# A change to a kernel

A Trainium2 kernel in Tile for eight cores. Each change is traced through the code before it is run; then its result is given, and at the end why.

## The inputs

From the reference program:

~~~python
D_MODEL = 1024
BATCH = 1
SEQ = 1024
DEPTH = 1
N_HEADS = 8
HEAD_DIM = 64
ATTN_WIDTH = N_HEADS * HEAD_DIM
CONV_WIDTH = D_MODEL // 2
CONV_K = 3
FFN_CONV_K = 3
D_FF = 2816
Q_BLOCK = 128
N_MOD = 6
RMS_EPS = 1e-6
NEG_INF = -1e30
IN_SPLITS = [CONV_WIDTH, CONV_WIDTH, CONV_WIDTH,
             ATTN_WIDTH, ATTN_WIDTH, ATTN_WIDTH,
             N_HEADS,
             D_MODEL, D_MODEL]
IN_WIDTH = sum(IN_SPLITS)
IN_OFFSETS = list(np.cumsum(IN_SPLITS)[:-1])
kernel_name = "hybrid_shortconv_fox_convffn_adaln"
_drawn_inputs = setup_float32
def setup_float32(seed: int = 0) -> dict:
    key = jax.random.key(0)
    ks = jax.random.split(key, 17)
    L = DEPTH
    def nrm(k, shape, s):
        return jax.random.normal(k, shape, jnp.float32) * s
    return {
        "x": nrm(ks[0], (BATCH, SEQ, D_MODEL), 1.0),
        "c": nrm(ks[1], (BATCH, D_MODEL), 1.0),
        "w_ada": nrm(ks[2], (L, D_MODEL, N_MOD * D_MODEL), 0.5 * D_MODEL ** -0.5),
        "b_ada": nrm(ks[3], (L, N_MOD * D_MODEL), 0.02),
        "norm1_g": 1.0 + nrm(ks[4], (L, D_MODEL), 0.02),
        "w_in": nrm(ks[5], (L, D_MODEL, IN_WIDTH), D_MODEL ** -0.5),
        "b_f": 3.0 + nrm(ks[6], (L, N_HEADS), 0.5),
        "conv_a_w": nrm(ks[7], (L, CONV_K, CONV_WIDTH), CONV_K ** -0.5),
        "q_norm_g": 1.0 + nrm(ks[8], (L, HEAD_DIM), 0.02),
        "k_norm_g": 1.0 + nrm(ks[9], (L, HEAD_DIM), 0.02),
        "w_branch_a": nrm(ks[10], (L, CONV_WIDTH, D_MODEL), CONV_WIDTH ** -0.5),
        "w_branch_b": nrm(ks[11], (L, ATTN_WIDTH, D_MODEL), ATTN_WIDTH ** -0.5),
        "w_out": nrm(ks[12], (L, D_MODEL, D_MODEL), D_MODEL ** -0.5),
        "norm2_g": 1.0 + nrm(ks[13], (L, D_MODEL), 0.02),
        "w_up": nrm(ks[14], (L, D_MODEL, 2 * D_FF), D_MODEL ** -0.5),
        "conv_ffn_w": nrm(ks[15], (L, FFN_CONV_K, 2 * D_FF), FFN_CONV_K ** -0.5),
        "w_down": nrm(ks[16], (L, D_FF, D_MODEL), D_FF ** -0.5),
    }
def setup_float32(seed=0):
    import zlib
    import numpy as np
    out = dict(_drawn_inputs(seed))
    spreads = {}
    factors = {'norm1_g': 7.598,
     'b_f': 35.102,
     'q_norm_g': 64.0,
     'k_norm_g': 64.0,
     'norm2_g': 64.0,
     'w_branch_b': 3.641}
    for name, (base, spread) in spreads.items():
        noise = np.random.default_rng([zlib.crc32(name.encode()), seed]).standard_normal(out[name].shape)
        drawn = base * np.exp(spread * noise) if base else spread * noise
        out[name] = __import__('jax').numpy.asarray(drawn.astype(out[name].dtype))
    for name, factor in factors.items():
        out[name] = (out[name] * factor).astype(out[name].dtype)
    return out
def setup_inputs():
    return {k: jnp.asarray(v).astype(jnp.bfloat16) for k, v in setup_float32(0).items()}
~~~

## The kernel

This version passes the check below.

~~~python
import concourse.bass as bass
import concourse.tile as tile
from concourse import mybir
from contextlib import ExitStack
F32 = mybir.dt.float32
BF = mybir.dt.bfloat16
ALU = mybir.AluOpType
ACTF = mybir.ActivationFunctionType
AX = mybir.AxisListType
ET = mybir.EngineType
GROUPS = [list(range(8))]
EPS = 1e-6
LNEXP = "natural_log_exp_and_others"
SILU = "silu_and_others"
EXPTANH = "exp_and_others"
def input_shard_spec():
    w8 = ("core_a", "core_b", "hbm")
    return {
        "c": (None, w8),
        "w_ada": (None, w8, None),
    }
def kernel(tc, ins, outs):
    nc = tc.nc
    ve, sc, gp, pe, sp = nc.vector, nc.scalar, nc.gpsimd, nc.tensor, nc.sync
    x, out = ins["x"], outs[0]
    pid_sp = sp.partition_id()
    pid_v = ve.partition_id()
    pid_g = gp.partition_id()
    with ExitStack() as es:
        es.enter_context(nc.allow_low_precision(reason="bf16 operands"))
        es.enter_context(nc.allow_non_contiguous_dma(reason="small params"))
        wp = es.enter_context(tc.sbuf_pool(name="wp", bufs=1))
        wk = es.enter_context(tc.sbuf_pool(name="wk", bufs=2))
        pp = es.enter_context(tc.psum_pool(name="pp", bufs=1))
        es.enter_context(tc.manual_schedule(engines={ET.PE, ET.Activation, ET.DVE, ET.SP, ET.Pool}))
        def ps1(name):
            return pp.tile([128, 512], F32, name=name, tag="ps1", bufs=8)
        def psb(name):
            return pp.tile([128, 8, 128], BF, name=name, tag="ps1", bufs=8)
        def sb(shape, dt, name, tag=None):
            return wp.tile(shape, dt, name=name, tag=tag or name)
        xg = sb([128, 8, 8, 128], BF, "xg")
        mg0 = sb([128, 8, 16], F32, "mg0")
        mg1 = sb([128, 8, 32], F32, "mg1")
        yar = sb([128, 4, 130], BF, "yar")
        ybr = sb([128, 4, 130], BF, "ybr")
        gr = sb([128, 2, 8, 130], BF, "gr")
        first = es.enter_context(ExitStack())
        cc = first.enter_context(tc.collective(
            replica_groups=GROUPS, sems=10, shared_outs=[t[:] for t in (xg, mg0, mg1, yar, ybr, gr)]))
        nsem = iter(range(10))
        def send(dst, src, **pat):
            s = cc.sems[next(nsem)]
            inc = cc.remote_dma_broadcast_einops(dst, src, remote_sem=s, **pat)
            cc.wait_inc(s, inc, acquire=[dst])
        loaded = []
        def load(dst, src, eng=None):
            if len(loaded) >= 3 and eng is None:
                gd = wk.tile([1, 2], BF, name="gd")
                sp.dma_start(out=gd[:], in_=loaded[-3])
            (eng or sp).dma_start(out=dst, in_=src)
            probe = dst
            while len(probe.shape) > 2:
                probe = probe[:, 0]
            loaded.append(probe[0:1, 0:2])
        def guard(src):
            gd = wk.tile([1, 2], src.dtype, name="gd0")
            sp.dma_start(out=gd[:, 0 : src.shape[1]], in_=src)
        c_sb = sb([128, 1], BF, "c_sb")
        sc.dma_start(out=c_sb[:], in_=ins["c"][0, :].rearrange("(p o) -> p o", o=1))
        wada0 = sb([128, 2048], BF, "wada0")
        sc.dma_start(out=wada0[:], in_=ins["w_ada"][0, :, 0:2048])
        sc.preload_act_table_set(LNEXP)
        xo = sb([128, 1024], BF, "xo", "kT")
        sp.dma_start(out=xo[:], in_=x[0, bass.ds(pid_sp * 128, 128), :])
        bfr = sb([128, 1], BF, "bfr")
        prmA = sb([56, 128], BF, "prmA")
        qkg = sb([128, 1], BF, "qkg")
        win = ins["w_in"][0].rearrange("(k p) e -> p k e", p=128)
        wq = sb([128, 8, 193], BF, "wq")
        def load_q(i, o):
            load(wq[:, :, 64 * i : 64 * i + 64], win[:, :, bass.ds(pid_sp * 64 + o, 64)])
        load_q(0, 1536)
        guard(wada0[0:1, 0:2])
        load_q(1, 2048)
        load_q(2, 2560)
        sp.dma_start(out=wq[:, :, 192:193], in_=win[:, :, bass.ds(pid_sp + 3072, 1)])
        hot = sb([128, 256], BF, "hot", "rb2")
        ve.memset(hot[:], 0.0)
        def warm(n):
            for _ in range(2 * n):
                p = ps1("warm")
                pe.matmul(p[:, 0:256], lhsT=hot[:, 0:128], rhs=hot[:], start=True, stop=True)
        warm(8)
        ident = sb([128, 128], BF, "ident")
        gp.memset(ident[:], 0.0)
        gp.affine_select(out=ident[:], in_=ident[:], compare_op=ALU.not_equal, fill=1.0, base=0,
                         pattern=[[-1, 128]], channel_multiplier=1)
        gp.dma_start(out=prmA[0:48, :], in_=ins["b_ada"][0].rearrange("(k p) -> k p", p=128))
        gp.dma_start(out=prmA[48:56, :], in_=ins["norm1_g"][0].rearrange("(k p) -> k p", p=128))
        gp.dma_start(out=qkg[0:64, :], in_=ins["q_norm_g"][0].rearrange("(p o) -> p o", o=1))
        gp.dma_start(out=qkg[64:128, :], in_=ins["k_norm_g"][0].rearrange("(p o) -> p o", o=1))
        gp.dma_start(out=bfr[:], in_=ins["b_f"][0:1, bass.ds(pid_g, 1)].to_broadcast([128, 1]))
        onesf = sb([128, 128], F32, "onesf")
        ve.memset(onesf[:], 1.0)
        meanb = sb([128, 128], BF, "meanb")
        ve.memset(meanb[:], 1.0 / 1024)
        blk = sb([128, 128], BF, "blk")
        ve.memset(blk[:], 0.0)
        ve.memset(blk[0:64, 0:64], 1.0 / 64)
        ve.memset(blk[64:128, 64:128], 1.0 / 64)
        epsc = sb([128, 1], F32, "epsc")
        ve.memset(epsc[:], EPS)
        vn = sb([128, 8, 65], BF, "vn")
        ve.memset(vn[:, :, 64:65], 1.0)
        f5 = sb([128, 8, 5], BF, "f5")
        ve.memset(f5[:, :, 0:2], 1.0)
        pre = sb([128, 9], F32, "pre")
        ve.memset(pre[:, 0:1], 0.0)
        cf = sb([128, 4], F32, "cf")
        ve.tensor_scalar(cf[:, 0:1], c_sb[:], -1.0, 80.0, ALU.mult, ALU.min)
        sc.activation(cf[:, 1:2], cf[:, 0:1], ACTF.Exp)
        ve.tensor_scalar(cf[:, 1:2], cf[:, 1:2], 1.0, None, ALU.add)
        ve.reciprocal(cf[:, 2:3], cf[:, 1:2])
        ve.tensor_tensor(cf[:, 3:4], cf[:, 2:3], c_sb[:], ALU.mult)
        chl = sb([128, 2], BF, "chl")
        ve.tensor_copy(chl[:, 0:1], cf[:, 3:4])
        ve.tensor_tensor(chl[:, 1:2], cf[:, 3:4], chl[:, 0:1], ALU.subtract)
        modT = sb([128, 48], F32, "modT")
        own0 = sb([128, 16], F32, "own0")
        own1 = sb([128, 32], F32, "own1")
        def mod_part(w, n, own):
            p = ps1("modp")
            for j in range(n):
                pe.matmul(p[:, 2 * j : 2 * j + 2], lhsT=w[:, 128 * j : 128 * j + 128], rhs=chl[:], start=True, stop=True)
            ve.tensor_reduce(out=own[:, 0:n], in_=p[:, 0 : 2 * n].rearrange("p (n t) -> p n t", t=2), axis=AX.X, op=ALU.add)
        mod_part(wada0, 16, own0)
        send(mg0[:], own0[:], repeat="R p f -> S p R f")
        xsq = sb([128, 1024], BF, "xsq", "qT")
        ssq = sb([128, 2], F32, "ssq")
        inv = sb([128, 2], F32, "inv")
        sc.activation(xsq[:, 0:512], xo[:, 0:512], ACTF.Square, accum_out=ssq[:, 0:1])
        ve.scalar_tensor_tensor(out=xsq[:, 512:1024], in0=xo[:, 512:1024], scalar=1.0, in1=xo[:, 512:1024],
                                op0=ALU.mult, op1=ALU.mult, accum_out=ssq[:, 1:2])
        warm(2)
        prmT = sb([128, 68], F32, "prmT")
        pt = psb("prmp")
        pe.transpose(pt[:, 0, 0:56], prmA[:], ident[0:56, 0:56])
        ve.tensor_tensor(inv[:, 0:1], ssq[:, 0:1], ssq[:, 1:2], ALU.add)
        ve.tensor_copy(prmT[:, 0:56], pt[:, 0, 0:56])
        sc.activation(inv[:, 1:2], inv[:, 0:1], ACTF.Ln, bias=epsc[:], scale=1.0 / 1024)
        sc.activation(inv[:, 1:2], inv[:, 1:2], ACTF.Exp, scale=-0.5)
        ve.tensor_reduce(out=modT[:, 0:16], in_=mg0[:].rearrange("p r n -> p n r"), axis=AX.X, op=ALU.add)
        ve.tensor_tensor(modT[:, 0:16], modT[:, 0:16], prmT[:, 0:16], ALU.add)
        a1 = sb([128, 8], F32, "a1")
        ve.scalar_tensor_tensor(out=a1[:], in0=modT[:, 8:16], scalar=1.0, in1=prmT[:, 48:56], op0=ALU.add, op1=ALU.mult)
        dg = sb([128, 2, 128], BF, "dg")
        ve.tensor_scalar(dg[:, 0, :], ident[:], inv[:, 1:2], None, ALU.mult)
        ve.scalar_tensor_tensor(out=dg[:, 1, :], in0=ident[:], scalar=inv[:, 1:2], in1=dg[:, 0, :],
                                op0=ALU.mult, op1=ALU.subtract)
        xh = sb([2, 1024], BF, "xh")
        sp.dma_start(out=xh[:], in_=x[0, bass.ds(((pid_sp + 7) % 8) * 128 + 126, 2), :])
        prmB = sb([55, 128], BF, "prmB")
        sp.dma_start(out=prmB[0:8, :], in_=ins["norm2_g"][0].rearrange("(k p) -> k p", p=128))
        for h in range(2):
            sp.dma_start(out=prmB[8:11, 64 * h : 64 * h + 64], in_=ins["conv_a_w"][0][:, bass.ds(pid_sp * 64, 64)])
        cfw = sb([44, 3, 128], BF, "cfw")
        ph = [ps1(f"ph{k}") for k in range(8)]
        for k in range(8):
            for t in range(2):
                pe.matmul(ph[k][:, 0:128], lhsT=xo[:, 128 * k : 128 * k + 128],
                          rhs=dg[:, t, :], start=t == 0, stop=t == 1)
        h1 = sb([128, 8, 128], BF, "h1", "sqk")
        for k in range(8):
            src = ph[k][:, 0:128]
            if k % 2:
                sc.activation(h1[:, k, :], src, ACTF.Identity, bias=modT[:, k : k + 1], scale=a1[:, k : k + 1])
            else:
                ve.tensor_scalar(h1[:, k, :], src, a1[:, k : k + 1], modT[:, k : k + 1], ALU.mult, ALU.add)
        for q in range(4):
            send(xg[:, :, 2 * q : 2 * q + 2, :], h1[:, 2 * q : 2 * q + 2, :], repeat="R p k t -> S p R k t")
        identf = sb([128, 128], F32, "identf")
        ve.tensor_copy(identf[:], ident[:])
        qkgf = sb([128, 1], F32, "qkgf")
        ve.tensor_scalar(qkgf[0:64, :], qkg[0:64, :], 0.125, None, ALU.mult)
        ve.tensor_copy(qkgf[64:128, :], qkg[64:128, :])
        trif = sb([128, 128], F32, "trif")
        gp.affine_select(out=trif[:], in_=onesf[:], compare_op=ALU.is_ge, fill=0.0, base=0,
                         pattern=[[1, 128]], channel_multiplier=-1)
        bff = sb([128, 1], F32, "bff")
        ve.tensor_copy(bff[:], bfr[:])
        qT = sb([69, 1024], BF, "qT")
        kT = sb([69, 1024], BF, "kT")
        gp.memset(qT[64:69, :], 1.0)
        cmask = sb([128, 128], BF, "cmask")
        gp.memset(cmask[:], 0.0)
        gp.affine_select(out=cmask[:], in_=cmask[:], compare_op=ALU.is_ge, fill=-1e30, base=0,
                         pattern=[[-1, 128]], channel_multiplier=1)
        gp.memset(qT[64:66, :], 0.0)
        cmaskT = sb([128, 128], BF, "cmaskT")
        gp.memset(cmaskT[:], 0.0)
        gp.affine_select(out=cmaskT[:], in_=cmaskT[:], compare_op=ALU.is_ge, fill=-1e30, base=0,
                         pattern=[[1, 128]], channel_multiplier=-1)
        T = sb([128, 514], F32, "T")
        gp.memset(T[0:64, 0:2], 0.0)
        mall = sb([128, 8], F32, "mall")
        gp.memset(mall[:], 1.0)
        gp.memset(mall[:, 0:1], 0.0)
        yas = sb([64, 8, 130], BF, "yas")
        ybs = sb([64, 8, 130], BF, "ybs")
        gs = [sb([128, 8, 130], BF, f"gs{i}") for i in range(2)]
        for t in (yas, ybs, gs[0], gs[1]):
            gp.memset(t[:, 0, 0:2], 0.0)
        guard(h1[0:1, 7, 0:2])
        wcr = sb([128, 8, 448], BF, "wcr")
        for k in (0, 4):
            load(wcr[:, k : k + 4, 192:448], win[:, k : k + 4, bass.ds(pid_sp * 256 + 3080, 256)])
        for i, o in enumerate((512, 1024, 0)):
            load(wcr[:, :, 64 * i : 64 * i + 64], win[:, :, bass.ds(pid_sp * 64 + o, 64)])
        sp.dma_start(out=cfw[:], in_=ins["conv_ffn_w"][0].rearrange("t (k p) -> k t p", p=128))
        wada1 = sb([128, 4096], BF, "wada1")
        for i in range(2):
            load(wada1[:, 2048 * i : 2048 * i + 2048], ins["w_ada"][0, :, 2048 + 2048 * i : 4096 + 2048 * i])
        wab = sb([128, 8, 1024], BF, "wab")
        for i, nme in enumerate(("w_branch_a", "w_branch_b")):
            for j in (0, 2):
                load(wab[:, 4 * i + j : 4 * i + j + 2, :],
                     ins[nme][0].rearrange("(q j) d -> q j d", j=4)[:, j : j + 2, :])
        wo = sb([128, 8, 1024], BF, "wo")
        wor = ins["w_out"][0].rearrange("(k p) d -> p k d", p=128)
        for k in range(0, 8, 2):
            load(wo[:, k : k + 2], wor[:, k : k + 2])
        wur = ins["w_up"][0].rearrange("(k p) (g f) -> p k g f", p=128, g=2)
        wdr = ins["w_down"][0].rearrange("(f p) d -> p f d", p=128)
        wu = [None] * 11
        wd = []
        def fill_up(w, i, gs=(0, 1), eng=None):
            for g in gs:
                load(w[:, :, g, :], wur[:, :, g, 256 * i : 256 * i + 256], eng)
        def load_up(i, tag):
            wu[i] = sb([128, 8, 2, 256], BF, f"wu{i}", tag)
            fill_up(wu[i], i)
        def load_down(i, tag):
            w = sb([128, 22, 256], BF, f"wd{i}", tag)
            for f0, f1 in ((0, 11), (11, 22)):
                load(w[:, f0:f1, :], wdr[:, f0:f1, 256 * i : 256 * i + 256])
            wd.append(w)
        for i in range(2):
            load_up(i, None)
        wu[2] = sb([128, 8, 2, 256], BF, "wu2")
        fill_up(wu[2], 2, (0,))
        xown = sb([128, 8, 130], BF, "xown")
        def residual():
            pt = psb("xtp")
            for k in range(8):
                pe.transpose(pt[:, k, :], xo[:, 128 * k : 128 * k + 128], ident[:])
            ve.tensor_copy(xown[:, :, 2:130], pt[:])
        def residual_halo():
            pt = psb("xhp")
            for k in range(8):
                pe.transpose(pt[:, k, 0:2], xh[:, 128 * k : 128 * k + 128], ident[0:2, 0:2])
            ve.tensor_copy(xown[:, :, 0:2], pt[:, :, 0:2])
        pqk = [ps1(f"pqk{h}") for h in range(2)]
        sqk = sb([128, 1024], BF, "sqk")
        rst = sb([128, 1024], F32, "rst")
        nfl = sb([128, 8], F32, "nfl")
        pvf = [ps1(f"pvf{h}") for h in range(2)]
        def qkvf(q):
            for h in range(2):
                for k in (2 * q, 2 * q + 1):
                    pe.matmul(pqk[h][:], lhsT=wq[:, k, 0:128], rhs=xg[:, 4 * h : 4 * h + 4, k, :],
                              start=k == 0, stop=k == 7)
            for b in range(8):
                for k in (2 * q, 2 * q + 1):
                    pe.matmul(pvf[b // 4][:, 65 * (b % 4) : 65 * (b % 4) + 65], lhsT=xg[:, b, k, :], rhs=wq[:, k, 128:193],
                              start=k == 0 and b % 4 == 0, stop=k == 7 and b % 4 == 3)
        def qk_norm(h):
            cs = slice(512 * h, 512 * h + 512)
            pv = ps1("pss")
            pe.matmul(pv[:], lhsT=blk[:], rhs=sqk[:, cs], start=True, stop=True)
            sc.activation(rst[:, cs], pv[:], ACTF.Ln, bias=epsc[:])
            sc.activation(rst[:, cs], rst[:, cs], ACTF.Exp, scale=-0.5)
        def qk_put(h):
            cs = slice(512 * h, 512 * h + 512)
            ve.scalar_tensor_tensor(out=qT[0:64, cs], in0=pqk[h][0:64, :], scalar=qkgf[0:64, :], in1=rst[0:64, cs],
                                    op0=ALU.mult, op1=ALU.mult)
            ve.scalar_tensor_tensor(out=kT[0:64, cs], in0=pqk[h][64:128, :], scalar=qkgf[64:128, :],
                                    in1=rst[64:128, cs], op0=ALU.mult, op1=ALU.mult)
        def vf_put(h):
            hb = slice(4 * h, 4 * h + 4)
            pr = pvf[h][:, 0:260].rearrange("p (b e) -> p b e", e=65)
            ve.tensor_scalar(nfl[:, hb], pr[:, :, 64], bff[:], -1.0, ALU.add, ALU.mult)
            ve.tensor_copy(vn[:, hb, 0:64], pr[:, :, 0:64])
        def proj(p, c0, n, h):
            for k in range(8):
                pe.matmul(p, lhsT=wcr[:, k, c0 : c0 + n], rhs=xg[:, 4 * h : 4 * h + 4, k, :], start=k == 0, stop=k == 7)
        cvn = sb([128, 512], F32, "cvn")
        y = sb([128, 512], F32, "y")
        def conv_in(h):
            p = ps1("cvp")
            proj(p[:], 0, 128, h)
            me, ot = (slice(0, 64), slice(64, 128)) if h == 0 else (slice(64, 128), slice(0, 64))
            sc.copy(cvn[me, :], p[ot, :])
            def fin():
                ve.tensor_tensor(T[me, 2:514], p[me, :], cvn[me, :], ALU.mult)
            return fin
        def gates(g, h, mid=None):
            p = ps1("gat")
            for k in range(8):
                if mid and k == 4:
                    mid()
                pe.matmul(p[:], lhsT=wcr[:, k, 192 + 128 * g : 320 + 128 * g], rhs=xg[:, 4 * h : 4 * h + 4, k, :],
                          start=k == 0, stop=k == 7)
            def fin():
                sc.copy(gs[g][:, 4 * h : 4 * h + 4, 2:130], p[:].rearrange("p (s f) -> p s f", f=128))
            return fin
        def gates_send(g):
            ve.tensor_copy(gs[g][:, 1:8, 0:2], gs[g][:, 0:7, 128:130])
            send(gr[:, g], gs[g][:], rearrange="R p S f -> S p R f")
        sg = sb([128, 2, 8, 130], F32, "sg")
        def tanh(g):
            sc.activation(sg[:, g], gr[:, g], ACTF.Tanh, scale=0.5)
        residual()
        warm(5)
        for q in range(4):
            qkvf(q)
        for h in range(2):
            sc.activation(sqk[:, 512 * h : 512 * h + 512], pqk[h][:], ACTF.Square)
            vf_put(h)
        lf = sb([128, 8], F32, "lf")
        tf = sb([128, 8], F32, "tf")
        sc.activation(tf[:], nfl[:], ACTF.Abs)
        sc.activation(tf[:], tf[:], ACTF.Exp, scale=-1.0)
        sc.activation(tf[:], tf[:], ACTF.Ln, bias=1.0)
        ve.scalar_tensor_tensor(out=lf[:], in0=nfl[:], scalar=0.0, in1=tf[:], op0=ALU.max, op1=ALU.add)
        ve.tensor_tensor_scan(out=pre[:, 1:9], data0=onesf[:, 0:8], data1=lf[:], initial=0.0, op0=ALU.mult, op1=ALU.add)
        qk_norm(0)
        qk_norm(1)
        fr = sb([128, 8], F32, "fr")
        def cum():
            pc = ps1("cum")
            pe.matmul(pc[:, 0:8], lhsT=trif[:], rhs=lf[:], start=True, stop=False)
            pe.matmul(pc[:, 0:8], lhsT=onesf[:], rhs=pre[:, 0:8], start=False, stop=True)
            ve.tensor_copy(f5[:, :, 2], pc[:, 0:8])
            ve.tensor_tensor(fr[:], pc[:, 0:8], f5[:, :, 2], ALU.subtract)
            ve.tensor_copy(f5[:, :, 3], fr[:])
            ve.tensor_tensor(f5[:, :, 4], fr[:], f5[:, :, 3], ALU.subtract)
        nm = sb([128, 8], F32, "nm")
        nmh = sb([128, 8, 2], BF, "nmh")
        PT = sb([128, 12, 512], BF, "PT")
        nm2 = sb([128, 4, 2], F32, "nm2")
        def row_max(i):
            n = 128 * (i + 1)
            for c0 in range(0, n, 512):
                S = ps1("S")
                cn = min(512, n - c0)
                last = c0 + cn == n
                pe.matmul(S[:, 0:cn], lhsT=qT[:, 128 * i : 128 * i + 128], rhs=kT[:, c0 : c0 + cn],
                          start=True, stop=not last)
                if last:
                    pe.matmul(S[:, cn - 128 : cn], lhsT=ident[:], rhs=cmask[:], start=False, stop=True)
                dst = nm[:, i : i + 1] if n <= 512 else nm2[:, i - 4, c0 // 512 : c0 // 512 + 1]
                ve.tensor_reduce(out=dst, in_=S[:, 0:cn], axis=AX.X, op=ALU.max, negate=True)
        def split_max(h):
            hb = slice(4 * h, 4 * h + 4)
            if h:
                ve.tensor_tensor(nm[:, hb], nm2[:, :, 0], nm2[:, :, 1], ALU.min)
            ve.tensor_copy(nmh[:, hb, 0], nm[:, hb])
            ve.tensor_tensor(nmh[:, hb, 1], nm[:, hb], nmh[:, hb, 0], ALU.subtract)
        def put_max(h):
            p = ps1("nmp")
            for b4 in range(4):
                pe.matmul(p[64:66, 128 * b4 : 128 * b4 + 128], lhsT=nmh[:, 4 * h + b4, :], rhs=ident[:], start=True, stop=True)
            sc.copy(qT[64:66, 512 * h : 512 * h + 512], p[64:66, :])
        def attend(h, fill=()):
            fill = list(fill)
            nj = 4 * h + 4
            o = ps1("o")
            ov = o[:, 0:260].rearrange("p (b e) -> p b e", e=65)
            def av(j):
                for b in range(max(0, j - 4 * h), 4):
                    pe.matmul(ov[:, b, :], lhsT=PT[:, 4 * h + j, 128 * b : 128 * b + 128], rhs=vn[:, j, :],
                              start=j == 0 and b == 0, stop=j == nj - 1 and b == 3)
            for j in range(nj):
                q0 = max(0, 128 * j - 512 * h)
                s = ps1("sT")
                diag = 128 * j >= 512 * h
                pe.matmul(s[:, q0:512], lhsT=kT[:, 128 * j : 128 * j + 128], rhs=qT[:, 512 * h + q0 : 512 * h + 512],
                          start=True, stop=not diag)
                if diag:
                    pe.matmul(s[:, q0 : q0 + 128], lhsT=ident[:], rhs=cmaskT[:], start=False, stop=True)
                sc.activation(PT[:, 4 * h + j, q0:512], s[:, q0:512], ACTF.Exp)
                if fill:
                    fill.pop(0)()
                if j > 1:
                    av(j - 2)
            for f in fill:
                f()
            av(nj - 2)
            av(nj - 1)
            rl = sb([128, 4], F32, f"rl{h}")
            on = sb([128, 4, 64], BF, f"on{h}")
            def norm():
                ve.reciprocal(rl[:], ov[:, :, 64])
                ve.tensor_tensor(on[:], ov[:, :, 0:64], rl[:].unsqueeze(2).to_broadcast([128, 4, 64]), ALU.mult)
            def put():
                pt = psb("onp")
                for b in range(4):
                    pe.transpose(pt[0:64, b, :], on[:, b, :], ident[:])
                ve.tensor_copy(ybs[:, 4 * h : 4 * h + 4, 2:130], pt[0:64, 0:4, :])
                if h == 0:
                    ve.tensor_copy(ybs[:, 1:5, 0:2], ybs[:, 0:4, 128:130])
                else:
                    ve.tensor_copy(ybs[:, 5:8, 0:2], ybs[:, 4:7, 128:130])
            return norm, put
        g00 = gates(0, 0, cum)
        qk_put(0)
        pf = [ps1(f"fT{h}") for h in range(2)]
        for b in range(8):
            pe.matmul(pf[b // 4][64:69, 128 * (b % 4) : 128 * (b % 4) + 128], lhsT=f5[:, b, :], rhs=ident[:], start=True, stop=True)
        sc.copy(kT[64:69, 0:512], pf[0][64:69, :])
        sc.copy(kT[64:69, 512:1024], pf[1][64:69, :])
        g00()
        qk_put(1)
        g01 = gates(0, 1)
        g01()
        sc.preload_act_table_set(EXPTANH)
        for i in range(4):
            row_max(i)
        split_max(0)
        gates_send(0)
        c0 = conv_in(0)
        mod_part(wada1, 32, own1)
        send(mg1[:], own1[:], repeat="R p f -> S p R f")
        put_max(0)
        row_max(4)
        row_max(5)
        a0 = attend(0)
        tanh(0)
        row_max(6)
        row_max(7)
        split_max(1)
        c1 = conv_in(1)
        prmp = psb("prmp2")
        pe.transpose(prmp[:, 0, 0:11], prmB[0:11, :], ident[0:11, 0:11])
        ve.tensor_copy(prmT[:, 56:67], prmp[:, 0, 0:11])
        put_max(1)
        m0 = sb([128, 1], F32, "m0")
        ve.tensor_copy(m0[:], mall[:, bass.ds(pid_v, 1)])
        ve.tensor_reduce(out=modT[:, 16:48], in_=mg1[:].rearrange("p r n -> p n r"), axis=AX.X, op=ALU.add)
        ve.tensor_tensor(modT[:, 16:48], modT[:, 16:48], prmT[:, 16:48], ALU.add)
        a2 = sb([128, 8], F32, "a2")
        ve.scalar_tensor_tensor(out=a2[:], in0=modT[:, 32:40], scalar=1.0, in1=prmT[:, 56:64], op0=ALU.add, op1=ALU.mult)
        a2m = sb([128, 8], F32, "a2m")
        ve.tensor_scalar(a2m[:], a2[:], m0[:], None, ALU.mult)
        om = sb([128, 2], F32, "om")
        ve.tensor_scalar(om[:], m0[:].to_broadcast([128, 2]), -1.0, 1.0, ALU.mult, ALU.add)
        shm = sb([128, 8], F32, "shm")
        ve.tensor_scalar(shm[:], modT[:, 24:32], om[:, 0:1], -1.0, ALU.mult, ALU.mult)
        xab = sb([128, 8, 133], BF, "xab")
        ve.tensor_copy(xab[:, :, 130:133], modT[:, 24:32].unsqueeze(2).to_broadcast([128, 8, 3]))
        rb2 = sb([128, 133], F32, "rb2t")
        ve.memset(rb2[:, 130:133], 1.0)
        g1h = sb([128, 8], F32, "g1h")
        ve.tensor_scalar(g1h[:], modT[:, 16:24], 0.5, None, ALU.mult)
        dgm = sb([128, 8, 128], BF, "dgm", "sqk")
        ve.scalar_tensor_tensor(out=dgm[:], in0=ident[:].unsqueeze(1).to_broadcast([128, 8, 128]), scalar=1024.0,
                                in1=g1h[:].unsqueeze(2).to_broadcast([128, 8, 128]), op0=ALU.mult, op1=ALU.mult)
        g1r = sb([128, 1024], BF, "g1r", "wada1")
        def g1_row():
            for h in range(2):
                p = ps1("g1p")
                pe.matmul(p[:], lhsT=meanb[:], rhs=dgm[:, 4 * h : 4 * h + 4, :], start=True, stop=True)
                sc.copy(g1r[:, 512 * h : 512 * h + 512], p[:])
        def scale_out(eng, k, h=None):
            cs = slice(0, 1024) if h is None else slice(512 * h, 512 * h + 512)
            eng.tensor_tensor(wo[:, k, cs], wo[:, k, cs], g1r[:, cs], ALU.mult)
        c0()
        a0[0]()
        c1()
        ve.tensor_copy(T[64:128, 0:2], T[0:64, 512:514])
        ve.tensor_scalar(y[:], T[:, 2:514], prmT[:, 66:67], None, ALU.mult)
        ve.scalar_tensor_tensor(out=y[:], in0=T[:, 1:513], scalar=prmT[:, 65:66], in1=y[:], op0=ALU.mult, op1=ALU.add)
        ve.scalar_tensor_tensor(out=y[:], in0=T[:, 0:512], scalar=prmT[:, 64:65], in1=y[:], op0=ALU.mult, op1=ALU.add)
        pcb = ps1("cbp")
        def cb(k0):
            for k in range(k0, k0 + 2):
                for h in range(2):
                    pe.matmul(pcb[64 * h : 64 * h + 64, :], lhsT=wcr[:, k, 128:192], rhs=xg[:, 4 * h : 4 * h + 4, k, :],
                              start=k == 0, stop=k == 7)
        g10 = gates(1, 0)
        g10()
        def conv_out():
            for h in range(2):
                hp = slice(64 * h, 64 * h + 64)
                ve.tensor_tensor(yas[:, 4 * h : 4 * h + 4, 2:130], pcb[hp, :].rearrange("p (s f) -> p s f", f=128),
                                 y[hp, :].rearrange("p (s f) -> p s f", f=128), ALU.mult)
            ve.tensor_copy(yas[:, 1:8, 0:2], yas[:, 0:7, 128:130])
            send(yar[:], yas[:], rearrange="R (p j) S f -> S (R p) j f", sizes=dict(p=16, j=4))
        def last_gates():
            gates(1, 1)()
            gates_send(1)
        cfT = sb([128, 3, 44], F32, "cfT")
        def taps():
            pt = psb("cfp")
            for t in range(3):
                pe.transpose(pt[:, t, 0:44], cfw[:, t, :], ident[0:44, 0:44])
            ve.tensor_copy(cfT[:], pt[:, 0:3, 0:44])
        def conv_gate():
            cb(6)
            for h in range(2):
                scale_out(gp, 7, h)
            conv_out()
        def more():
            for k in (0, 2, 4):
                scale_out(ve, k)
            for h in range(2):
                scale_out(gp, 5, h)
            last_gates()
            a0[1]()
        def halo():
            residual_halo()
            scale_out(ve, 6)
            for h in range(2):
                scale_out(gp, 3, h)
        def start():
            cb(0)
            g1_row()
        a1 = attend(1, [start, lambda: cb(2), lambda: cb(4), conv_gate, more, lambda: None, halo, taps])
        ma = sb([128, 8, 130], BF, "ma", "wada0")
        mg = sb([128, 8, 130], BF, "mg", "kT")
        view = lambda t: t[:].rearrange("p (r i) e -> p i r e", i=2)
        def branch(b, src, i, r0):
            p = ps1("br")
            pr = p[:, 0:260].rearrange("p (s e) -> p s e", e=130)
            for s in range(2):
                d = 2 * (r0 + s) + i
                for j in range(4):
                    pe.matmul(pr[:, s, :], lhsT=wab[:, 4 * b + j, 128 * d : 128 * d + 128], rhs=src[:, j, :],
                              start=j == 0, stop=j == 3)
            return pr
        QS = ((0, 0), (0, 2), (1, 0), (1, 2))
        a1[0]()
        for i, r0 in QS:
            pr = branch(0, yar, i, r0)
            if i == 0 and r0 == 0:
                a1[1]()
                send(ybr[:], ybs[:], rearrange="R (p j) S f -> S (R p) j f", sizes=dict(p=16, j=4))
                fill_up(wu[2], 2, (1,), gp)
                wu[3] = sb([128, 8, 2, 256], BF, "wu3")
                fill_up(wu[3], 3, (0,), gp)
                guard(ybs[0:1, 7, 128:130])
                fill_up(wu[3], 3, (1,))
                for n in (4, 5):
                    load_up(n, None)
                load_up(6, "wcr")
                load_down(0, "wada1")
                tanh(1)
                sc.preload_act_table_set(LNEXP)
                scale_out(ve, 1)
            ve.scalar_tensor_tensor(out=view(ma)[:, i, r0 : r0 + 2, :], in0=sg[:, i, r0 : r0 + 2, :], scalar=1.0, in1=pr,
                                    op0=ALU.add, op1=ALU.mult)
        mbs = []
        def merge(n):
            i, r0 = QS[n]
            ve.tensor_tensor(view(mg)[:, i, r0 : r0 + 2, :], mbs[n][:], view(ma)[:, i, r0 : r0 + 2, :], ALU.add)
        for n, (i, r0) in enumerate(QS):
            pr = branch(1, ybr, i, r0)
            mbs.append(wk.tile([128, 2, 130], BF, name="mb", tag="mb"))
            ve.scalar_tensor_tensor(out=mbs[n][:], in0=sg[:, i, 4 + r0 : 6 + r0, :], scalar=1.0, in1=pr,
                                    op0=ALU.add, op1=ALU.mult)
            if n:
                merge(n - 1)
        merge(3)
        first.close()
        wu78 = sb([128, 2, 8, 2, 256], BF, "wu78", "wab")
        for i in (7, 8):
            wu[i] = wu78[:, i - 7]
            fill_up(wu[i], i)
        x2T = sb([128, 8, 130], F32, "x2T", "rst")
        sq2 = sb([128, 8, 130], BF, "sq2", "sqk")
        pos = [ps1(f"po{i}") for i in range(4)]
        KO = (0, 2, 4, 6, 1, 3, 5, 7)
        def out_mm(d, k):
            pe.matmul(pos[d // 2][:, 130 * (d % 2) : 130 * (d % 2) + 130], lhsT=wo[:, k, 128 * d : 128 * d + 128],
                      rhs=mg[:, k, :], start=False, stop=k == 7 and d % 2 == 1)
        for d in range(8):
            pe.matmul(pos[d // 2][:, 130 * (d % 2) : 130 * (d % 2) + 130], lhsT=ident[:], rhs=xown[:, d, :],
                      start=d % 2 == 0, stop=False)
        for k in KO[:4]:
            for d in range(8):
                out_mm(d, k)
        pov = [p[:, 0:260].rearrange("p (s e) -> p s e", e=130) for p in pos]
        for r in range(4):
            for k in KO[4:]:
                for d in (2 * r, 2 * r + 1):
                    out_mm(d, k)
            pr2 = slice(2 * r, 2 * r + 2)
            sc.activation(sq2[:, pr2, :], pov[r], ACTF.Square)
            ve.tensor_tensor(xab[:, pr2, 0:130], pov[r], a2[:, pr2].unsqueeze(2).to_broadcast([128, 2, 130]), ALU.mult)
            ve.scalar_tensor_tensor(out=xab[:, pr2, 0:2], in0=xab[:, pr2, 0:2], scalar=m0[:],
                                    in1=shm[:, pr2].unsqueeze(2).to_broadcast([128, 2, 2]), op0=ALU.mult, op1=ALU.add)
        aT = [sb([128, 11, 128], BF, f"aT{i}", t) for i, t in enumerate(("wq", "xown"))]
        def up_mm(js, src, n, mid=None):
            ps = [ps1("up") for _ in js]
            for k in range(8):
                if mid and k in mid:
                    mid[k]()
                for j, p in zip(js, ps):
                    for g in range(2):
                        pe.matmul(p[:, n * g : n * g + n],
                                  lhsT=wu[j // 2][:, k, g, 128 * (j % 2) : 128 * (j % 2) + 128], rhs=src[:, k, 0:n],
                                  start=k == 0 and g == 0, stop=k == 7 and g == 1)
            return [p[:, 0 : 2 * n].rearrange("p (s e) -> p s e", e=n) for p in ps]
        h2 = sb([128, 8, 130], BF, "h2", "qT")
        pss2 = ps1("ss2")
        def meansq(k0, k1):
            for k in range(k0, k1):
                pe.matmul(pss2[:, 0:130], lhsT=meanb[:], rhs=sq2[:, k, :], start=k == 0, stop=k == 7)
        def norm2():
            meansq(6, 8)
            for r in (0, 1):
                sc.copy(x2T[:, 2 * r : 2 * r + 2, :], pov[r])
            sc.activation(rb2[:, 0:130], pss2[:, 0:130], ACTF.Ln, bias=epsc[:])
            sc.activation(rb2[:, 0:130], rb2[:, 0:130], ACTF.Exp, scale=-0.5)
            for r in (2, 3):
                sc.copy(x2T[:, 2 * r : 2 * r + 2, :], pov[r])
            sc.preload_act_table_set(SILU)
            ve.scalar_tensor_tensor(out=rb2[:, 0:2], in0=rb2[:, 0:2], scalar=m0[:], in1=om[:], op0=ALU.mult, op1=ALU.add)
            for k in (6, 0, 2, 4):
                e = ve if k < 6 else gp
                t = wk.tile([128, 2, 130], F32, name="xs")
                e.tensor_tensor(t[:], xab[:, k : k + 2, 0:130], rb2[:, 0:130].unsqueeze(1).to_broadcast([128, 2, 130]), ALU.mult)
                e.tensor_tensor(h2[:, k : k + 2, :], t[:], modT[:, 24 + k : 26 + k].unsqueeze(2).to_broadcast([128, 2, 130]), ALU.add)
        def scaled(pr):
            v = wk.tile([128, 2, 133], F32, name="v")
            ve.tensor_tensor(v[:], pr, rb2[:].unsqueeze(1).to_broadcast([128, 2, 133]), ALU.mult)
            return v
        def up(j, pr):
            raw = j < NRAW
            n = 131 if raw else 128
            u = wk.tile([128, 2, 131], F32, name="u", bufs=3)
            w = lambda g, tap: cfT[:, tap, 22 * g + j : 22 * g + j + 1]
            for g in range(2):
                sc.activation(u[:, g, 0:n], pr[:, g, 2 : 2 + n], ACTF.Copy, scale=w(g, 2))
            third = NRAW <= j < 14
            if third:
                u3 = wk.tile([128, 128], F32, name="u3")
                sc.activation(u3[:], pr[:, 1, 0:128], ACTF.Copy, scale=w(1, 0))
            for t in (1, 0):
                for g in range(1 if third and t == 0 else 2):
                    ve.scalar_tensor_tensor(out=u[:, g, 0:n], in0=pr[:, g, t : t + n], scalar=w(g, t), in1=u[:, g, 0:n],
                                            op0=ALU.mult, op1=ALU.add)
            def fin():
                sl = wk.tile([128, 128], F32, name="sl", bufs=3)
                u1 = u[:, 1, 0:128]
                if third:
                    gp.tensor_tensor(u1, u1, u3[:], ALU.add)
                if raw:
                    sc.activation(sl[:], u[:, 0, 0:128], ACTF.Silu, bias=u[:, 0, 130:131])
                    gp.tensor_scalar(u1, u1, u[:, 1, 130:131], None, ALU.add)
                else:
                    sc.activation(sl[:], u[:, 0, 0:128], ACTF.Silu)
                gp.tensor_tensor(aT[j // 11][:, j % 11, :], sl[:], u1, ALU.mult)
            return fin
        pend = None
        NRAW = 3
        head = up_mm(range(NRAW), xab, 133, {4: lambda: meansq(0, 6), 6: norm2})
        for j in range(22):
            f = up(j, scaled(head[j]) if j < NRAW else up_mm((j,), h2, 130)[0])
            if pend:
                pend()
            pend = f
            if j == 3:
                load_up(9, "wu0")
                load_up(10, "wu1")
                for i, t in enumerate(("PT", "xg", "wo")):
                    load_down(i + 1, t)
        pend()
        og = [sb([128, 8, 256], BF, f"og{c}", t) for c, t in enumerate(("wada0", "cvn", "y", "gr"))]
        with tc.collective(replica_groups=GROUPS, shared_outs=[t[:] for t in og], sems=4, stream="out") as cc:
            nsem = iter(range(4))
            ob = {}
            def put(d):
                c, e = d // 2, d % 2
                if e == 0:
                    ob[c] = wk.tile([128, 256], BF, name="ob")
                pt = psb("otp")
                pe.transpose(pt[:, 0, :], of[d][:], ident[:])
                sc.copy(ob[c][:, 128 * e : 128 * e + 128], pt[:, 0, :])
                if e:
                    send(og[c][:], ob[c][:], repeat="R p f -> S p R f")
                    sp.dma_start(out=out[0][:, 256 * c : 256 * c + 256].rearrange("(r p) d -> p r d", p=128), in_=og[c][:])
            of = {}
            def dn(d, p, j0, j1):
                for j in range(j0, j1):
                    pe.matmul(p[:, 0:128], lhsT=wd[d // 2][:, j, 128 * (d % 2) : 128 * (d % 2) + 128],
                              rhs=aT[j // 11][:, j % 11, :], start=j == 0, stop=j == 21)
            def dn_put(d, p):
                of[d] = wk.tile([128, 128], BF, name="of")
                ve.scalar_tensor_tensor(out=of[d][:], in0=p[:, 0:128], scalar=modT[:, 40 + d : 41 + d],
                                        in1=x2T[:, d, 2:130], op0=ALU.mult, op1=ALU.add)
            pd = [ps1(f"dn{d}") for d in range(4)]
            for d in range(4):
                dn(d, pd[d], 0, 18)
            for d in range(4):
                dn(d, pd[d], 18, 22)
                dn_put(d, pd[d])
                if d:
                    put(d - 1)
            for d in range(4, 8):
                p = ps1("dn")
                dn(d, p, 0, 22)
                dn_put(d, p)
                put(d - 1)
            put(7)
~~~

## The check

Each version is built for the chip and then run in the instruction-level simulator with its race detector on. The run must end, and the outputs must be finite and agree with the reference within bounds. A version can fail by a data race, a semaphore race, a deadlock, NaN or inf, wrong values, a read of memory that it has not written, or a refusal by the build. The simulator fills memory that was never written with NaN and refuses most reads of bytes that still belong to an earlier tile. Tile gives a tile its slot at its first write; tiles of one tag take their slots in the order in which the code first writes them, while other ready work may be reordered; a deadlock over slots is found when the kernel is built. The race detector takes semaphore waits and drains, with what follows from them, as order. Queue order serves between TensorE's matmuls and transposes, except in the row-tile case below; on another engine it does not order a compute instruction's write after an earlier compute instruction's read, whatever the distance. It also counts as data races, when nothing orders them, two engines on one PSUM bank and 32-partition quadrant, reads included; two matmuls from different row tiles of one tiling mode into one bank and quadrant; and two Pool instructions in which different Q7 cores both read or both write the same 16 partitions, the cores being counted from each operand's start partition. A wait on an engine's compute instruction covers its earlier compute instructions. Most reads of SBUF or PSUM bytes last written under another tensor's name are refused, padding included.

## Change 1, to the kernel above

~~~diff
--- before.py
+++ after.py
@@ -1,6 +1,8 @@
 import concourse.bass as bass
 import concourse.tile as tile
 from concourse import mybir
+from concourse.libnrt import CoreAddress
+from concourse.replica_groups import get_dma_mask_from_physical, logical_to_physical_core_id
 from contextlib import ExitStack
 F32 = mybir.dt.float32
 BF = mybir.dt.bfloat16
@@ -678,39 +680,48 @@
                     load_down(i + 1, t)
         pend()
         og = [sb([128, 8, 256], BF, f"og{c}", t) for c, t in enumerate(("wada0", "cvn", "y", "gr"))]
+        obt = sb([128, 4, 256], BF, "ob", "kT")
+        ob = [obt[:, c, :] for c in range(4)]
+        of = {}
+        def put(d):
+            pt = psb("otp")
+            pe.transpose(pt[:, 0, :], of[d][:], ident[:])
+            sc.copy(ob[d // 2][:, 128 * (d % 2) : 128 * (d % 2) + 128], pt[:, 0, :])
+        def dn(d, p, j0, j1):
+            for j in range(j0, j1):
+                pe.matmul(p[:, 0:128], lhsT=wd[d // 2][:, j, 128 * (d % 2) : 128 * (d % 2) + 128],
+                          rhs=aT[j // 11][:, j % 11, :], start=j == 0, stop=j == 21)
+        def dn_put(d, p):
+            of[d] = wk.tile([128, 128], BF, name="of")
+            ve.scalar_tensor_tensor(out=of[d][:], in0=p[:, 0:128], scalar=modT[:, 40 + d : 41 + d],
+                                    in1=x2T[:, d, 2:130], op0=ALU.mult, op1=ALU.add)
+        pd = [ps1(f"dn{d}") for d in range(4)]
+        for d in range(4):
+            dn(d, pd[d], 0, 18)
+        for d in range(4):
+            dn(d, pd[d], 18, 22)
+            dn_put(d, pd[d])
+            if d:
+                put(d - 1)
+        for d in range(4, 8):
+            p = ps1("dn")
+            dn(d, p, 0, 22)
+            dn_put(d, p)
+            put(d - 1)
+        put(7)
         with tc.collective(replica_groups=GROUPS, shared_outs=[t[:] for t in og], sems=4, stream="out") as cc:
-            nsem = iter(range(4))
-            ob = {}
-            def put(d):
-                c, e = d // 2, d % 2
-                if e == 0:
-                    ob[c] = wk.tile([128, 256], BF, name="ob")
-                pt = psb("otp")
-                pe.transpose(pt[:, 0, :], of[d][:], ident[:])
-                sc.copy(ob[c][:, 128 * e : 128 * e + 128], pt[:, 0, :])
-                if e:
-                    send(og[c][:], ob[c][:], repeat="R p f -> S p R f")
-                    sp.dma_start(out=out[0][:, 256 * c : 256 * c + 256].rearrange("(r p) d -> p r d", p=128), in_=og[c][:])
-            of = {}
-            def dn(d, p, j0, j1):
-                for j in range(j0, j1):
-                    pe.matmul(p[:, 0:128], lhsT=wd[d // 2][:, j, 128 * (d % 2) : 128 * (d % 2) + 128],
-                              rhs=aT[j // 11][:, j % 11, :], start=j == 0, stop=j == 21)
-            def dn_put(d, p):
-                of[d] = wk.tile([128, 128], BF, name="of")
-                ve.scalar_tensor_tensor(out=of[d][:], in0=p[:, 0:128], scalar=modT[:, 40 + d : 41 + d],
-                                        in1=x2T[:, d, 2:130], op0=ALU.mult, op1=ALU.add)
-            pd = [ps1(f"dn{d}") for d in range(4)]
-            for d in range(4):
-                dn(d, pd[d], 0, 18)
-            for d in range(4):
-                dn(d, pd[d], 18, 22)
-                dn_put(d, pd[d])
-                if d:
-                    put(d - 1)
-            for d in range(4, 8):
-                p = ps1("dn")
-                dn(d, p, 0, 22)
-                dn_put(d, p)
-                put(d - 1)
-            put(7)
+            for arm in tc.SwitchCoreId([ET.Pool], n=128):
+                r = arm.logical % 8
+                base = arm.logical - r
+                peer = lambda q: logical_to_physical_core_id(base + q, arm.node_id_4)
+                mask = lambda q: 0xFFFF if q == 0 else get_dma_mask_from_physical(peer(q), peer(0))
+                root = CoreAddress.from_physical(peer(0))
+                total = sum(mask(q).bit_count() for q in range(8))
+                for c in range(5):
+                    if c < 4:
+                        cc.remote_dma(og[c][:, r, :], ob[c], remote_sem=cc.sems[c], pid=root.pnc,
+                                      routing_id=root.rid, dma_engine_mask=mask(r))
+                    if c and r == 0:
+                        cc.wait_inc(cc.sems[c - 1], total, acquire=[og[c - 1][:]])
+            for c in range(4):
+                sp.dma_start(out=out[0][:, 256 * c : 256 * c + 256].rearrange("(r p) d -> p r d", p=128), in_=og[c][:])
~~~

### Trace

1. The diff, hunk by hunk.
 - Imports: `CoreAddress`, `get_dma_mask_from_physical` and `logical_to_physical_core_id`. They touch no memory.
 - `obt` is new: [128, 4, 256] BF under tag `kT`. It replaces the rotating `wk` tiles `ob`; `ob[c]` is now a slice of it.
 - `put`, `dn`, `dn_put` and their loops move in front of the collective. `put` loses its `send` and its `sp.dma_start`.
 - In the collective, `tc.SwitchCoreId([ET.Pool], n=128)` gives one arm per core id. Each arm issues four `cc.remote_dma` calls into `og[c][:, r, :]`, all addressed to `root`, on `cc.sems[c]`.
 - `wait_inc` now stands under `if c and r == 0`, with the value `total`.
 - Four `sp.dma_start` calls from `og[c]` to `out` follow the switch, with no condition.

2. The slot of `obt`. Does it fit, and is the earlier tile finished? Tag `kT` has held `xo` (2048 B per partition), `kT` (2048 B) and `mg` (8·130·2 = 2080 B). `obt` needs 4·256·2 = 2048 B, so the tag does not grow. The last reader of `mg` is `out_mm`, `rhs=mg[:, k, :]`, and every `out_mm` call is issued before `norm2`'s results and the up and down matmuls. The first write of `obt` is `sc.copy` in `put(0)`, which needs a transpose that follows them on the TensorE queue. Tile also makes the release depend on all accessors of `mg`. Nothing after the diff reads `mg`. The slot is sound.

3. Are all bytes of `ob[c]` written before they are sent? d = 0 writes columns 0:128 of `ob[0]`, and d = 1 writes 128:256. In the middle, d = 4 and d = 5 fill `ob[2]`. Last, d = 6 and d = 7 fill `ob[3]`, with `put(7)` issued before the collective opens. All eight halves carry the name `obt`, written by ScalarE. The Pool send reads them as a cross-engine dependence on the same tile, which Tile tracks. They are written in full.

4. Rotation of `of` and the PSUM tiles. `of[d]` has two slots (`wk` has `bufs=2`). In the loop, `dn_put(d)` writes `of[d]` and then `put(d-1)` transposes `of[d-1]`. When `of[2]` takes the slot of `of[0]`, `put(0)` has already been issued, at d = 1. On PSUM, four `dn` tiles are open and `otp` takes a fifth of the eight `ps1` slots. From d = 4 each iteration takes one `dn` and one `otp`, whose earlier users are finished in order. This is the former loop without its sends, so no cycle arises.

5. Removed with the old block: four broadcast sends, each with a `wait_inc(..., acquire=[og[c]])` on every core, and each followed by the output DMA. Formerly every core received all eight rows of `og[c]` and waited for them. It remains to see which cores still do.

6. Arms by hand. The arm with logical 0 has r = 0 and base = 0; it sends `ob[c]` to `og[c][:, 0, :]` of peer(0). The arm with logical 3 has r = 3, base = 0, and sends to `og[c][:, 3, :]` of peer(0). The arm with logical 7 has r = 7 and sends to row 7 of peer(0). Eight different r fill eight disjoint rows, each [128, 256], matching `ob[c]`. The destination is always `root.pnc` and `root.rid`; no arm names any other receiver.

7. Semaphores. On the root, `cc.sems[c]` should receive the increments of eight senders. `total` sums the bit counts of `mask(q)` for q = 0 to 7, and each sender uses the same `mask(r)`. If an increment is one per engine in the mask, the sum meets the wait exactly; how `remote_dma` counts is not printed. Each c has its own semaphore, so c = 1 cannot fill the wait of c = 0. At c = 4 no send is issued and only sems[3] is waited on. The Trainium skill's DMA page says that only the full count means that all the data has landed; the root waits for that.

8. May a remote sender write the root's `og` while the root still uses the slot's earlier tile? The slots are `wada0` (then `ma`), `cvn`, `y` and `gr`. They are named in `shared_outs` of the collective, as formerly, and the collective now opens after all down work was issued. The entry handshake is inside the library and not printed; nothing here weakens it.

9. What does core 3 hold in `og[0]` when the last loop runs? `for c in range(4): sp.dma_start(out=..., in_=og[c][:])` lies outside `arm` and outside `r == 0`, and SP is not among the switch engines. All eight cores execute it. On core 3 no local instruction writes `og[0]`: its only named destinations are in step 6, all at peer(0). Its arm skips `wait_inc`, so nothing is acquired either.

10. Which bytes are those? Tag `wada0` first held `wada0` (2048·2 = 4096 B), then `ma` (2080 B), and `og[0]` covers 8·256·2 = 4096 B. On cores 1 to 7 the first 2080 B were last written as `ma`, the rest as `wada0`. `og[1]` covers bytes of `cvn`, `og[2]` of `y`, `og[3]` of `gr`. Does a declaration in `shared_outs` count as a write? It passes access patterns to the collective, and no printed line places data there. The simulator refuses most reads of bytes last written under another tensor's name, and the SP DMA on a non-root core is such a read. The bytes would also be wrong as `out` on that core.

11. Could Tile hide this by ordering? Its build sees `acquire=[og[c-1][:]]` in the r = 0 arms, so the dependence of the SP DMA appears satisfied at build. That orders the instruction; it moves no data to cores 1 to 7. The finding stands at run time.

12. Weighing. The buffer move, rotations and row indices close. The read in step 9 is met on seven cores on every schedule, before any output comparison. The forecast is a refused read of earlier tiles' bytes in `og[0]`. The remaining doubt is whether the collective itself marks `og` as owned on every core and whether only core 0's output is compared.

Verdict before the run: it reads memory that it has not written, or goes out of bounds (chance of passing: 27 in 100).

### Result

The version read memory that it had not written, or went out of bounds.

~~~text
concourse.bass_interp.WorkerFailure: Worker process crashed during simulation: 2 (exit code 1), 3 (exit code 1), 4 (exit code 1), 5 (exit code 1), 6 (exit code 1), 8 (exit code 1)
Worker 2 raised RuntimeError: Attempt to read data for sbuf tensor og0_1859 (id: 223) accessed memory that's potentially conflicting with
- wada0_122 (line 43, id: 13)
- ma_924 (line 43, id: 115)
(The othe
~~~

## Trying a fix

Step 9 found it, with step 10 naming the bytes: the refused tensor `og0_1859` is `og[0]`, and `wada0_122` and `ma_924` are its tag's earlier tiles. The output DMA can run only in the `r == 0` arms, on their engine, Pool, after the wait; that is the cure tried here.

~~~diff
--- before.py
+++ after.py
@@ -724,4 +724,3 @@
                     if c and r == 0:
                         cc.wait_inc(cc.sems[c - 1], total, acquire=[og[c - 1][:]])
-            for c in range(4):
-                sp.dma_start(out=out[0][:, 256 * c : 256 * c + 256].rearrange("(r p) d -> p r d", p=128), in_=og[c][:])
+                        gp.dma_start(out=out[0][:, 256 * c - 256 : 256 * c].rearrange("(r p) d -> p r d", p=128), in_=og[c - 1][:])
~~~

Only the root now reads `og`, and each read waits for its own arm's `total`. At c = 1 to 4 the column slices cover 0 to 1024 once. Pool waits for slice c - 1 only after sending slice c, so no peer waits on it in a cycle. Two doubts remain: whether `total` matches what `remote_dma` adds, and whether the comparison takes `out` from the root alone. Neither is printed, but a pass is likelier than not. Chance of passing: 66 in 100.

The patched version passed the check.

The pass confirms that in this check seven cores may leave `out` unwritten and that waiting for `total` works; the patched version was not run on a chip. It cures the fault. It gives up the SP queue for the output: on the root, slice c + 1 is sent behind the wait for slice c - 1. "On their engine, Pool" is no must: adding `ET.SP` to the switch and keeping `sp.dma_start` in the arm would likely serve.

## Why change 1 failed

The check's own rule decides: most reads of SBUF or PSUM bytes last written under another tensor's name are refused, and the printed message shows that this one is. Before the change, each broadcast wrote `og[c]` on all eight cores, and `acquire` made every output DMA wait for it. After the change every send goes to `peer(0)`, but the output DMAs after the switch still read `og[c]` on all eight cores.

The join pads the arms that announced no count, so a later read waits for the largest one; that orders the read and supplies no bytes. On a chip the failing version would copy stale bytes to `out` on seven cores, while the root's path is sound.

The trace in hindsight. The forecast was right. Steps 9 and 10 decided it, and 2080 and 4096 recount correctly.

Step 9 is false in "so nothing is acquired either": the read follows the join, so it waits for the padded largest count on every core. Step 7 is false in "only sems[3] is waited on": `wait_inc` executes no wait there; later accesses of `og[3]` wait, and so does the end of the kernel. Step 3 is false in "carry the name `obt`": `obt` is the Python variable, and the tile's name is `ob`.

The result settles step 12's first doubt: the collective does not make the bytes of `og` readable on every core. The patched version bears on the second: it passed with seven cores that store nothing in `out`. It also passed with the unchanged `total`, which supports the counting in step 7. Step 8 rested on library lines not printed.

To carry over. When a broadcast becomes a send to one root, list every unconditional read of the destination that the other cores still execute, and find the write, local or sent to that core, under that tile's name; a wait that is padded at a join brings no data.
